# A change to a kernel

A Trainium2 kernel in raw Bass. Each change is traced through the code before it is run; then its result is given, and at the end why.

## The inputs

From the reference program:

~~~python
D_MODEL = 1024
BATCH = 1
SEQ = 512
DEPTH = 1
DEC_BATCH = 8
DEC_SEQ = 1
PAST_LEN = 4096
PAGE_SIZE = 128
D_MIX = D_MODEL
D_POOL = D_MIX // 4
D_CONV = D_MIX // 4
D_LRU = D_MIX // 2
D_IN = D_POOL + 2 * D_CONV + 2 * D_LRU
SPLITS = (D_POOL, D_POOL + D_CONV, D_POOL + 2 * D_CONV, D_POOL + 2 * D_CONV + D_LRU)
POOL_WINDOWS = (2, 4, 8, 16)
N_POOL_GROUPS = len(POOL_WINDOWS)
POOL_GROUP = D_POOL // N_POOL_GROUPS
POOL_BUF = max(POOL_WINDOWS) - 1
CONV_WIDTH = 31
CONV_BUF = CONV_WIDTH - 1
LRU_CONV_WIDTH = 4
LRU_BUF = LRU_CONV_WIDTH - 1
LRU_HEADS = 8
LRU_HEAD_DIM = D_LRU // LRU_HEADS
LRU_C = 8.0
N_EXPERTS = 32
TOP_K = 4
D_FF = D_MODEL
SWIGLU_ALPHA = 1.702
SWIGLU_LIMIT = 7.0
MOE_BLOCK = 128
RMS_EPS = 1e-6
LN_EPS = 1e-5
kernel_name = "hybrid_pool_conformer_rglru_moe_decoder_step"
~~~

The reference program's inputs, by name, type and shape:

~~~text
x_prompt: float32 [1, 512, 1024]
x_sample: float32 [8, 1, 1024]
state_pool: float32 [1, 8, 15, 256]
state_conv: float32 [1, 8, 30, 256]
state_lru_conv: float32 [1, 8, 3, 512]
state_lru_h: float32 [1, 8, 512]
c_prompt: float32 [1, 1024]
c_sample: float32 [8, 1024]
ada_w: float32 [1, 1024, 6144]
ada_b: float32 [1, 6144]
norm1_g: float32 [1, 1024]
w_in: float32 [1, 1024, 1792]
pool_w: float32 [1, 4, 64, 64]
pool_scale: float32 [1, 256]
conv_dw: float32 [1, 31, 256]
conv_b: float32 [1, 256]
conv_ln_g: float32 [1, 256]
conv_ln_b: float32 [1, 256]
lru_conv_w: float32 [1, 4, 512]
lru_conv_b: float32 [1, 512]
lru_wa: float32 [1, 8, 64, 64]
lru_ba: float32 [1, 512]
lru_wx: float32 [1, 8, 64, 64]
lru_bx: float32 [1, 512]
lru_lambda: float32 [1, 512]
w_out: float32 [1, 1024, 1024]
norm2_g: float32 [1, 1024]
router_w: float32 [1, 1024, 32]
router_b: float32 [1, 32]
moe_w_gate: float32 [1, 32, 1024, 1024]
moe_b_gate: float32 [1, 32, 1024]
moe_w_up: float32 [1, 32, 1024, 1024]
moe_b_up: float32 [1, 32, 1024]
moe_w_down: float32 [1, 32, 1024, 1024]
moe_b_down: float32 [1, 32, 1024]
final_g: float32 [1024]
~~~

## The kernel

This version passes the check below. Parts that the changes do not touch are left out, as marked.

~~~python
from contextlib import ExitStack
import concourse.bass as bass
from concourse import mybir
F32 = mybir.dt.float32
F32R = mybir.dt.float32r
I32 = mybir.dt.int32
U32 = mybir.dt.uint32
ALU = mybir.AluOpType
ACT = mybir.ActivationFunctionType
AX = mybir.AxisListType
P = 128
D = 1024
KC = D // P
SEQ, NB = 512, 8
TOK = SEQ + NB
TT = SEQ // P + 1
ROWS = [P] * (TT - 1) + [NB]
NC = NB + 1
D_POOL, D_CONV, D_LRU = 256, 256, 512
D_IN = D_POOL + 2 * D_CONV + 2 * D_LRU
PB, CB, LB = 15, 30, 3
CW, LW = 31, 4
E, K, DFF = 32, 4, 1024
K_PE = 2
XTRA = 16
TASKS = E + XTRA
CH = 2048
R_LO, R_HI = 8, 4
ADA_A = 8
WIN = D_IN // 256
ADA_B = 16
WOUT = 4
C_WIN, C_ADAB, C_WOUT = ADA_A, ADA_A + WIN, ADA_A + WIN + ADA_B
C_MOE = C_WOUT + WOUT
PER = 12
FIRST = 8
HI2 = 6
LO_POOL = (1, 4, 7, 10)
N_AT = 60
GLU_MAX = 6.99995324
USED0, LO0 = 16, 8
PRM_LOADS, BC_LOADS = 22, 9
WOUT_AT = {5: (0,), 6: (1, 2), 7: (3,)}
WIN_ORDER = [1, 2, 3, 4, 0, 5, 6]
RMS_EPS, LN_EPS = 1e-6, 1e-5
def trunk_program(nc, x_prompt, x_sample, state_pool, state_conv, state_lru_conv, state_lru_h, c_prompt, c_sample,
# ... lines 47 to 51 left out
    top = nc.sbuf_usable_end
    def place(start, *items):
        out, at = [], base + start
        for name, shape, dt in items:
            out.append(nc.alloc_sbuf_tensor_at(name, shape, dt, offset=at))
            n = 4
            for s in shape[1:]:
                n *= s
            at += -(-n // 32) * 32
        assert at <= top, (name, at, top)
        return out, at - base
    (w_lo, w_hi), X0 = place(0, ("w_lo", [P, R_LO, CH], F32R), ("w_hi", [P, R_HI, CH], F32R))
    (raw,), _ = place(0, ("raw", [P, R_LO, CH], F32))
    (ident, tri, ones, iota1, pmod, prmT, etab, bsel, cols, task_i, cT, tokv, wts, wfull, adab), XC = place(
        X0, ("ident", [P, P], F32), ("tri", [P, P], F32), ("ones", [P, P], F32), ("iota1", [P, P], F32),
        ("pmod", [P, P], F32), ("prmT", [P, 112], F32), ("etab", [P, TASKS + 2], F32), ("bsel", [12, 12, NC], F32),
        ("cols", [P, 64], F32), ("task_i", [1, 64], I32), ("cT", [P, KC, NC], F32), ("tokv", [P, TT, K], F32),
        ("wts", [P, TT, K], F32), ("wfull", [P, TT, E], F32), ("adab", [12, 512], F32))
    A0 = XC
    (hT_hi, hT_lo), W0 = place(A0, ("hT_hi", [P, KC, TOK], F32R), ("hT_lo", [P, KC, TOK], F32R))
    (oT, oS), OEND = place(A0, ("oT", [P, TT - 1, 2, KC, P], F32R), ("oS", [P, 2, KC, NB], F32R))
    assert OEND <= W0
    (bias_raw, scr1), _ = place(A0, ("bias_raw", [2 * E, 2 * DFF], F32), ("scr1", [P, D], F32))
    (W,), Z0 = place(W0, ("W", [P, 10, TOK], F32))
    (x1,), _ = place(W0, ("x1", [P, TT, D], F32))
    PW = PB + SEQ
    (tail,), _ = place(W0, ("tail", [38, 3 * 512], F32))
    (modA, cv, lr, ng, c_all, st_pool, st_conv, st_lru, st_h, hf, mT, hs), Z1 = place(
        Z0, ("modA", [NC, 2048], F32), ("cv", [35, D_CONV], F32), ("lr", [8, D_LRU], F32), ("ng", [1, D], F32),
        ("c_all", [NC, D], F32), ("st_pool", [NB * PB, D_POOL], F32),
        ("st_conv", [NB * PB, 2, D_CONV], F32), ("st_lru", [NB * LB, D_LRU], F32), ("st_h", [NB, D_LRU], F32),
        ("hf", [P, 2, TOK], F32), ("mT", [P, 2 * KC, NC], F32), ("hs", [P, KC, NB], F32))
    (u_pool, a_conv, v_conv, sg_conv, x_lru, g_lru), B0 = place(
        Z0, ("u_pool", [P, 2, PB + TOK], F32), ("a_conv", [P, 2, CB + TOK], F32), ("v_conv", [P, 2, TOK], F32),
        ("sg_conv", [P, 2, TOK], F32), ("x_lru", [P, 4, LB + TOK], F32), ("g_lru", [P, 4, TOK], F32))
    (bd_pool, bd_a, bd_x, modst, sT_conv, sT_pool, sT_lru, sT_h, h_tail, rc16,
# ... lines 88 to 94 left out
    (btab,), _ = place(B2, ("btab", [P, 2 * DFF], F32R))
# ... lines 96 to 116 left out
    (raw2,), _ = place(N0 + 4096, ("raw2", [P, 4, CH], F32))
# ... lines 118 to 127 left out
    mod_d = nc.dram_tensor("mod_scratch", (NC, 4 * D), F32).ap()
    x2_d = nc.dram_tensor("x2_scratch", (TT * P, D), F32).ap()
    h2_d = nc.dram_tensor("h2_scratch", (TOK, D), F32).ap()
    y_d = nc.dram_tensor("y_scratch", (TOK * K, D), F32).ap()
    ctx = ExitStack()
    with ctx:
        psum = ctx.enter_context(nc.psum_tensor("psum", [P, 8, 512], F32))
        bk = [psum[:, i, :] for i in range(8)]
        def pair(i):
            return psum[:, i:i + 2, 0:TOK // 2]
        def two(ap):
            return ap.rearrange("p (h n) -> p h n", h=2)
        def sem(name):
            return ctx.enter_context(nc.semaphore(name))
        raw_full = [sem(f"raw_full{i}") for i in range(R_LO)]
        hi_done, lo_done, chunk_used = sem("hi_done"), sem("lo_done"), sem("chunk_used")
# ... lines 144 to 160 left out
        pool_in, pool_ps, oT_done = sem("pool_in"), sem("pool_ps"), sem("oT_done")
# ... lines 162 to 164 left out
        x2_loaded, wo_ps, x2_done, x2_spill = sem("x2_loaded"), sem("wo_ps"), sem("x2_done"), sem("x2_spill")
        sd2_done, h2_ready, h2_spill, h2T_ps, h2T_done, logit_ps = (
            sem("sd2_done"), sem("h2_ready"), [sem("h2_spill0"), sem("h2_spill1")], sem("h2T_ps"), sem("h2T_done"), sem("logit_ps"))
        exp_in, exp_done, o_split, mu_ps, pp_done, slots_done, idx_ps, tables_done = (
            sem("exp_in"), sem("exp_done"), sem("o_split"), sem("mu_ps"), sem("pp_done"), sem("slots_done"),
            sem("idx_ps"), sem("tables_done"))
# ... lines 171 to 181 left out
        def cvp(row, m):
            return prmT[:, 35 * m + row:35 * m + row + 1]
        def lrp(row, m):
            return prmT[:, 70 + 8 * m + row:70 + 8 * m + row + 1]
        WO_BANK = (6, 4)
        N1G = 102
        EPS, LNEPS, SSQ, RSTD, SP8, SAVE, SSQ2, SD2, WCOL = 0, 1, 2, 8, 14, 30, 32, 44, 50
        def halves(ap):
            return ap.rearrange("p (k n) -> p k n", k=4)
        def wide(ap):
            return ap.rearrange("p (k n) -> p k n", k=KC)
        def z_wait(eng, z):
            if z % 2:
                eng.wait_ge(chunk_used, C_WIN + z // 2 + 1)
            else:
                eng.wait_ge(z_ps, z // 2 + 1)
        def split_no(c):
            return c - ADA_A if c < C_ADAB else c - ADA_A - ADA_B
        def hi_slot(c):
            return w_hi[:, split_no(c) % R_HI, :]
        def at(s, c):
            if isinstance(s, int):
                if c < 0:
                    return at(s - 1, c + PER)
                return USED0 + (c + 1 if s == 0 else PER * s - (PER - FIRST) + c + 1)
            return s * PER + (USED0 + c + 1 - (PER - FIRST))
        def last_at(n, c):
            return n * PER + (USED0 + c + 1 - PER)
        def lo_at(s, c):
            by_pool = sum(j <= c for j in LO_POOL)
            first = sum(j < FIRST for j in LO_POOL)
            if c in LO_POOL:
                return m_lop, by_pool if isinstance(s, int) and s == 0 else \
                    s * len(LO_POOL) + (first - len(LO_POOL) + by_pool)
            of = PER - len(LO_POOL)
            return m_lo, LO0 + c + 1 - by_pool if isinstance(s, int) and s == 0 else \
                s * of + (LO0 + FIRST - first - of + c + 1 - by_pool)
        def last_lo_at(n, c):
            sem_, count = lo_at(n, c)
            early = sum(j < FIRST for j in LO_POOL)
            return sem_, count - (early if c in LO_POOL else FIRST - early)
        def m_raw(c):
            return raw[:, c, :] if c < R_LO else raw2[:, c - R_LO, :]
        def m_wlo(c):
            return w_lo[:, c, :] if c < R_LO else w_lo2[:, c - R_LO, :]
        def m_whi(c):
            return w_hi[:, c % HI2, :] if c % HI2 < R_HI else w_hi2[:, c % HI2 - R_HI, :]
        def full(s, c):
            return s * 16 + 16 if c < FIRST else s * 16
        def tasks(eng, cycle):
            cycle(0)
            cycle(1)
            with eng.Fori(2, E) as s:
                cycle(s)
            eng.wait_ge(tables_done, 1)
            n = eng.value_load(task_i[0:1, N_AT:N_AT + 1], min_val=E, max_val=TASKS)
            with eng.Fori(E, TASKS) as s:
                with eng.If(s < n):
                    cycle(s)
            return n
        def wo_wait(eng, t):
            if t == TT - 1:
                eng.wait_ge(chunk_used, C_WOUT + WOUT)
            else:
                eng.wait_ge(wo_ps, t + 1)
        def o_parts(hl, kk):
            return oT[:, :, hl, kk, :], oS[:, hl, kk, :]
        def by_tile(ap):
            return ap[:, 0:SEQ].rearrange("p (t c) -> p t c", c=P), ap[:, SEQ:TOK]
        block = ctx.enter_context(nc.Block())
        @block.sync
        def _(sp):
            sp.dma_start(c_all[0:NB, :], c_sample).then_inc(c_loaded, 16)
            sp.dma_start(c_all[NB:NC, :], c_prompt).then_inc(c_loaded, 16)
            sp.dma_start(adab[:, :], ada_b[0].rearrange("(n c) -> n c", c=512)).then_inc(adab_loaded, 16)
            loads = [0]
            def load_p(dst, src):
                sp.dma_start(dst, src).then_inc(prm_loaded, 16)
                loads[0] += 1
            def small_loads():
                load_p(cv[0:CW, :], conv_dw[0])
                load_p(cv[31:32, :], conv_b)
# ... lines 264 to 283 left out
                assert loads[0] == PRM_LOADS
            def load(c, src):
                slot = c % R_LO
                if c >= R_LO:
                    sp.wait_ge(chunk_used, c - R_LO + 1)
                sp.dma_start(raw[:, slot, :].rearrange("p (k n) -> p k n", k=src.shape[1]), src)\
                    .then_inc(raw_full[slot], 16)
            ada = ada_w[0].rearrange("(k p) n -> p k n", p=P)
            win = w_in[0].rearrange("(k p) n -> p k n", p=P)
# ... lines 293 to 311 left out
            def rows_of(mat, e, j):
                if isinstance(e, int):
                    m = mat[0, e].rearrange("(k p) n -> p k n", p=P)
                else:
                    m = mat[0, bass.ds(e, 1)].rearrange("o (k p) n -> p (o k) n", p=P)
                return m[:, 2 * j:2 * j + 2, :]
            def m_load(c, src):
                sp.dma_start(m_raw(c).rearrange("p (k n) -> p k n", k=2), src).then_inc(m_full[c], 16)
            def gate_up(s, e):
                for c in range(FIRST):
                    if isinstance(s, int) and s == 0:
                        sp.wait_ge(chunk_used, C_MOE)
                    else:
                        sp.wait_ge(m_used, at(s, c - PER))
                    m_load(c, rows_of((moe_w_gate, moe_w_up)[c // 4], e, c % 4))
            def down(s, e):
                for c in range(FIRST, PER):
                    if isinstance(s, int) and s == 1:
                        sp.wait_ge(tables_done, 1)
                    else:
                        sp.wait_ge(m_used, at(s, c - PER))
                    m_load(c, rows_of(moe_w_down, e, c % 4))
# ... lines 334 to 375 left out
        def _(g):
            n_chain = [0]
            def link(ins):
                n_chain[0] += 1
                ins.then_inc(pool_chain, 1)
                g.wait_ge(pool_chain, n_chain[0])
            g.memset(bd_pool[:, :, :], 0.0)
# ... lines 383 to 420 left out
            A, B = v_conv, sg_conv
# ... lines 422 to 425 left out
            link(tt(A[:, :, 0:SEQ], u_pool[:, :, PB:PB + SEQ], u_pool[:, :, PB - 1:PB + SEQ - 1], ALU.add))
            def double(dst, src, q, m, w):
                link(g.tensor_copy(dst[q, m, 0:w], src[q, m, 0:w]))
                link(tt(dst[q, m, w:SEQ], src[q, m, w:SEQ], src[q, m, 0:SEQ - w], ALU.add))
# ... lines 430 to 432 left out
            double(A, B, all_, 1, 4)
            double(B, A, low_, 1, 8)
            for q, m, s in ((top_, 0, A), (low_, 0, B), (top_, 1, A), (low_, 1, B)):
                inv = cols[q, WCOL + m:WCOL + m + 1]
                link(tt(head[q, :], s[q, m, 0:16], rc16[q, m, :], ALU.mult))
                link(g.tensor_scalar(A[q, m, 0:SEQ], s[q, m, 0:SEQ], inv, None, ALU.mult))
                link(g.tensor_copy(A[q, m, 0:16], head[q, :]))
                link(g.tensor_scalar(A[q, m, SEQ:TOK], win_s[q, m, :], inv, None, ALU.mult))
                link(tt(A[q, m, :], A[q, m, :], u_pool[q, m, PB:PB + TOK], ALU.subtract))
            g.memset(head[:, :], 0.0).then_inc(pool_d_done, 1)
            def lru_out(m):
                j = m % 2
                g.wait_ge(mix_done, m + 2)
                g.wait_ge(z_ev, m + 9)
                link(tt(W[:, 4 + j, :], W[:, 2 + j, :], g_lru[:, m, :], ALU.mult))
                for o, w in zip(o_parts(0, 4 + m), by_tile(W[:, 4 + j, :])):
                    link(g.tensor_copy(o, w))
                for lo_, hi_, w in zip(o_parts(1, 4 + m), o_parts(0, 4 + m), by_tile(W[:, 4 + j, :])):
                    ins = tt(lo_, w, hi_.bitcast(F32), ALU.subtract)
                ins.then_inc(oT_done, 1)
            z_wait(g, 13)
            lru_out(0)
            lru_out(1)
            lru_out(2)
            lru_out(3)
            g.wait_ge(mod_out, 128)
            g.wait_ge(tail_ps, 1)
            g.wait_ge(o_split, 4)
            g.wait_ge(oT_done, 4)
            g.dma_start(x2[:, 0:TT - 1, :], x_prompt[0].rearrange("(t p) d -> p t d", p=P)).then_inc(x2_loaded, 16)
            g.dma_start(x2[0:NB, TT - 1, :], x_sample.rearrange("b s d -> (b s) d")).then_inc(x2_loaded, 16)
            for dst, src in ((g1b, 0), (sh2b, 1), (A2b, 2)):
                g.dma_start(dst[:, :], mod_d[NB:NC, src * D:(src + 1) * D].to_broadcast([P, D])).then_inc(bc_loaded, 16)
            for dst, src in ((g1s, 0), (sh2s, 1), (A2s, 2)):
                g.dma_start(dst[:, :], mod_d[0:NB, src * D:(src + 1) * D]).then_inc(bc_loaded, 16)
            g.dma_start(h2f[:, 0, :], norm2_g.to_broadcast([P, D])).then_inc(bc_loaded, 16)
            g.dma_start(rw[:, :, :], router_w[0].rearrange("(k p) e -> p k e", p=P)).then_inc(bc_loaded, 16)
            g.dma_start(rbb[:, :], router_b.to_broadcast([P, E])).then_inc(bc_loaded, 16)
            for t in range(TT):
                g.wait_ge(x2_done, 2 * t + 2)
                g.dma_start(x2_d[t * P:t * P + ROWS[t], :], x2[0:ROWS[t], t, :]).then_inc(x2_spill, 16)
            g.wait_ge(x2_spill, 16 * TT)
            g.wait_ge(h2_ready, TT)
            link(g.memset(xrow[:, :], 0.0))
            def lo(s, c, last=False):
                g.wait_ge(m_hi, last_at(s, c) if last else at(s, c))
                tt(m_wlo(c), m_raw(c), m_whi(c).bitcast(F32), ALU.subtract).then_inc(m_lop, 1)
            h2_last, y_last = g.to_reg(TOK - 1), g.to_reg(TOK * K - 1)
            def gather(i, count):
                at_ = slice(i, i + 1) if isinstance(i, int) else bass.ds(i, 1)
                g.tensor_copy(gcur[:, :], gidx[:, at_]).then_inc(cur_done, 1)
                g.wait_ge(cur_done, count)
                g.sem_inc(cur_set, 1)
                g.indirect_dma_start(
                    out=xrow[:, :], out_offset=None, in_=h2_d,
                    in_offset=bass.IndirectOffsetOnAxis(ap=gcur[:, 0:1], axis=0),
                    bounds_check=h2_last, oob_is_err=False).then_inc(x_rows, 16)
            def scatter(i, count):
                at_ = slice(i, i + 1) if isinstance(i, int) else bass.ds(i, 1)
                g.tensor_copy(scur[:, :], sidx[:, at_]).then_inc(cur_done, 1)
                g.wait_ge(cur_done, count)
                g.sem_inc(cur_set, 1)
                g.indirect_dma_start(
                    out=y_d, out_offset=bass.IndirectOffsetOnAxis(ap=scur[:, 0:1], axis=0), in_=yst[:, :],
                    in_offset=None, bounds_check=y_last, oob_is_err=False).then_inc(y_out, 16)
# ... lines 498 to 526 left out
        def _(act):
            ac = nc.scalar
            n_chain = [0]
            def link(ins):
                n_chain[0] += 1
                ins.then_inc(act_chain, 1)
                act.wait_ge(act_chain, n_chain[0])
            def hi(c):
                slot, use = c % R_LO, c // R_LO
                act.wait_ge(raw_full[slot], 16 * (use + 1))
                if split_no(c) >= R_HI:
                    before = c - R_HI if c < C_WOUT else c - R_HI - ADA_B
                    act.wait_ge(chunk_used, before + 1)
                ac.activation(hi_slot(c), raw[:, slot, :], ACT.Copy).then_inc(hi_done, 1)
            act.wait_ge(c_loaded, 32)
            ac.activation(modA[0:NC, 0:D], c_all[:, :], ACT.Sigmoid).then_inc(silu_done, 1)
            def small_parameters():
                act.wait_ge(prm_ps, 1)
                link(ac.activation(prmT[:, 0:110], bk[6][:, 0:110], ACT.Copy))
                act.wait_ge(st_ps, 1)
                ac.activation(sT_pool[:, :, :].rearrange("p a b -> p (a b)"), bk[5][:, 0:240], ACT.Copy)
                ac.activation(sT_lru[:, :, :].rearrange("p a b -> p (a b)"), bk[5][:, 240:336], ACT.Copy)
                ac.activation(sT_h[:, :, :].rearrange("p a b -> p (a b)"), bk[5][:, 336:368], ACT.Copy)
                link(ac.activation(sT_conv[:, :, :].rearrange("p a b -> p (a b)"), bk[7][:, 0:480], ACT.Copy))
                link(ac.activation(cols[:, SP8:SP8 + 4], prmT[:, 77:78 + 24:8], ACT.Abs))
                ac.activation(cols[:, SP8 + 4:SP8 + 8], cols[:, SP8:SP8 + 4], ACT.Exp, scale=-1.0).then_inc(prm_done, 1)
            def squares():
                act.wait_ge(x_loaded, 32)
                act.wait_ge(consts_done, 1)
                for t in range(TT):
                    link(ac.activation(scr1[0:ROWS[t], :], x1[0:ROWS[t], t, :], ACT.Square,
                                       accum_out=cols[0:ROWS[t], SSQ + t:SSQ + t + 1]))
                ac.activation(cols[:, RSTD:RSTD + TT], cols[:, SSQ:SSQ + TT], ACT.Sqrt, scale=1.0 / D,
                              bias=cols[:, EPS:EPS + 1]).then_inc(ss1_done, 1)
            for n in range(4):
                act.wait_ge(chunk_used, 2 * n + 2)
                if n == 0:
                    act.wait_ge(cT_done, 1)
# ... lines 565 to 580 left out
            def z_tile():
                z_wait(act, zi[0])
                zi[0] += 1
                return pair(2 * ((zi[0] - 1) % 2))
            def gates(m):
                j = m % 2
                act.wait_ge(gates_ps, m + 1)
                link(ac.activation(two(W[:, 2 + j, :]), pair(4), ACT.Sigmoid, bias=lrp(5, m)))
                ac.activation(two(W[:, 4 + j, :]), pair(6), ACT.Sigmoid, bias=lrp(6, m)).then_inc(gates_done, 1)
                ac.activation(W[:, 2 + j, :], W[:, 2 + j, :], ACT.Tanh, scale=cols[:, SP8 + m:SP8 + m + 1])\
                    .then_inc(lru_act, 1)
            def roots(m):
                act.wait_ge(lru_dve, m + 1)
                ac.activation(W[:, 2 + m % 2, :], W[:, 2 + m % 2, :], ACT.Sqrt, scale=4.0).then_inc(lru_sqrt, 1)
            for i in range(WIN):
                if i + 3 < WIN:
                    hi(C_WIN + i + 3)
                for j in range(2):
# ... lines 599 to 603 left out
                    if tile_ >= 10:
                        act.wait_ge(prm_done, 1)
                        ac.activation(two(g_lru[:, tile_ - 10, :]), src, ACT.Gelu_apprx_tanh).then_inc(z_ev, 1)
                    elif tile_ >= 6:
                        dst = x_lru[:, tile_ - 6, LB:LB + TOK]
                        ac.activation(two(dst), src, ACT.Copy).then_inc(z_ev, 1)
                    elif tile_ >= 4:
                        ac.activation(two(sg_conv[:, tile_ - 4, :]), src, ACT.Sigmoid).then_inc(z_ev, 1)
                    else:
                        ac.activation(two(v_conv[:, tile_ - 2, :]), src, ACT.Copy).then_inc(z_ev, 1)
                if i == 3:
                    gates(0)
# ... lines 616 to 620 left out
            for n in range(8):
                act.wait_ge(chunk_used, C_ADAB + 2 * n + 2)
                if n:
                    act.wait_ge(mod_out, 16 * n)
# ... lines 625 to 648 left out
                if n == 6:
                    act.wait_ge(oT_done, 4)
                    for m in range(2):
                        act.wait_ge(pool_ps, m + 1)
                        ac.activation(two(W[:, m, :]), pair(4 + 2 * m), ACT.Copy, scale=cvp(34, m))\
                            .then_inc(pool_in, 1)
            act.wait_ge(tail_ps, 1)
            act.wait_ge(o_split, 4)
            ac.activation(tail[0:23, 0:256], bk[0][0:23, 0:256], ACT.Copy)
            ac.activation(tail[0:38, 256:512], bk[0][0:38, 256:512], ACT.Copy)
# ... lines 659 to 661 left out
            for dst, src in ((pool_p[0, 0], tail[0:15, 0:256]), (pool_s[0, :, PB - 1, :], tail[15:23, 0:256]),
                             (conv_p[0, 0], tail[0:30, 256:512]), (conv_s[0, :, CB - 1, :], tail[30:38, 256:512]),
                             (lruc_p[0, 0], tail[0:3, 512:1024]), (lruc_s[0, :, LB - 1, :], tail[3:11, 512:1024]),
                             (lruh_p[0], tail[0:1, 1024:1536]), (lruh_s[0], tail[1:9, 1024:1536])):
                act.dma_start(dst, src).then_inc(tail_out, 16)
            def sq2(t, n):
                r = ROWS[t]
                act.wait_ge(x2_done, 2 * t + n + 1)
                link(ac.activation(bk[1][0:r, :], x2[0:r, t, 512 * n:512 * n + 512], ACT.Square,
                                   accum_out=cols[0:r, SSQ2 + 2 * t + n:SSQ2 + 2 * t + n + 1]))
# ... lines 672 to 687 left out
            def m_split(s, c, last=False):
                act.wait_ge(m_full[c], full(s, c))
                if last:
                    act.wait_ge(m_used, at(s, c - PER))
                elif not (isinstance(s, int) and s == 0 and c < HI2):
                    act.wait_ge(m_used, at(s, c) - HI2 if not (isinstance(s, int) and s == 1 and 2 <= c < HI2)
                                else at(0, c))
                ac.activation(m_whi(c), m_raw(c), ACT.Copy).then_inc(m_hi, 1)
            def x_even(i):
                act.wait_ge(xt_ps, i + 1)
                for h in range(2):
                    ac.activation(xg_hi[:, 4 * h:4 * h + 4, :].rearrange("p a b -> p (a b)"), bk[6 + h], ACT.Copy)\
                        .then_inc(xg_a, 1)
            def a_even(i):
                act.wait_ge(at_ps, i + 1)
                for h in range(2):
                    ac.activation(aT_hi[:, 4 * h:4 * h + 4, :].rearrange("p a b -> p (a b)"), bk[6 + h], ACT.Copy)\
                        .then_inc(aT_a, 1)
            def y_even(done, used):
                act.wait_ge(m_used, used)
                act.wait_ge(y_out, done)
                ac.activation(yst[:, 0:512], bk[4], ACT.Copy).then_inc(y_a, 1)
            def gated(s):
                act.wait_ge(m_used, at(s, 3))
                if not (isinstance(s, int) and s == 0):
                    act.wait_ge(act_done, s * 2)
                for h in range(2):
                    ac.activation(glu[:, 512 * h:512 * h + 512], bk[h], ACT.Gelu_apprx_sigmoid).then_inc(glu_done, 1)
# ... lines 716 to 752 left out
            def diagonals(t):
                r = ROWS[t]
                for j in range(K_PE):
                    ac.activation(diag[0:r, t % 2, j, 0:r], ident[0:r, 0:r], ACT.Copy, scale=wts[0:r, t, j:j + 1])\
                        .then_inc(diag_done, 1)
# ... lines 758 to 771 left out
        def _(dve):
            v = nc.vector
            n_chain = [0]
            def mark(ins):
                n_chain[0] += 1
                ins.then_inc(dve_chain, 1)
                return n_chain[0]
            def link(ins):
                dve.wait_ge(dve_chain, mark(ins))
            def lo(c):
                dve.wait_ge(hi_done, split_no(c) + 1)
                v.tensor_tensor(w_lo[:, c % R_LO, :], raw[:, c % R_LO, :], hi_slot(c).bitcast(F32),
                                ALU.subtract).then_inc(lo_done, 1)
            dve.wait_ge(silu_done, 1)
            v.tensor_tensor(c_all[:, :], c_all[:, :], modA[0:NC, 0:D], ALU.mult).then_inc(cT_ps, 1)
            dve.wait_ge(cT_ps, 2)
            src = bk[4][:, 0:KC * NC].rearrange("p (k c) -> p k c", k=KC)
            v.tensor_copy(cT[:, :, :], src).then_inc(cT_done, 1)
            dve.wait_ge(bias_loaded, 64)
            link(v.memset(btab[:, :].bitcast(F32), 0.0))
# ... lines 792 to 815 left out
            for k in range(KC):
                dve.wait_ge(h1_act, k + 1)
                link(v.tensor_copy(hT_hi[:, k, 0:SEQ], hf[:, k % 2, 0:SEQ]))
                v.tensor_tensor(hT_lo[:, k, 0:SEQ], hf[:, k % 2, 0:SEQ], hT_hi[:, k, 0:SEQ].bitcast(F32),
                                ALU.subtract).then_inc(hT_done, 1)
            u, w1, w2, w3 = (cols[:, SP8 + 4 * i:SP8 + 4 * i + 4] for i in (1, 2, 3, 0))
            link(v.tensor_scalar(w1, u, 2.0, None, ALU.add))
# ... lines 823 to 836 left out
            def short_conv(m):
                dve.wait_ge(z_ev, m + 5)
                if m >= 2:
                    dve.wait_ge(oT_done, m - 1)
                o = W[:, m % 2, :]
                S = sT_lru[:, m, :].rearrange("p (b r) -> p b r", b=NB)
                link(v.tensor_scalar(o[:, 0:SEQ], x_lru[:, m, 0:SEQ], lrp(0, m), lrp(4, m), ALU.mult, ALU.add))
                link(v.tensor_scalar(o[:, SEQ:TOK], S[:, :, 0], lrp(0, m), lrp(4, m), ALU.mult, ALU.add))
                for k in range(1, LW):
# ... lines 846 to 849 left out
                    if k < LW - 1:
                        link(ins)
                ins.then_inc(xc_done, 1)
            def before_root(m):
                xc, q, ii = (W[:, 2 * b + m % 2, :] for b in range(3))
                dve.wait_ge(lru_act, m + 1)
                dve.wait_ge(gates_done, m + 1)
                link(v.tensor_tensor(ii, ii, xc, ALU.mult))
                link(v.tensor_copy(cols[:, SAVE + m % 2:SAVE + m % 2 + 1], ii[:, 0:1]))
                k = mark(v.tensor_scalar(xc, q, 1.0, None, ALU.add))
                dve.wait_ge(dve_chain, k)
                v.reciprocal(xc, xc).then_inc(lru_dve, 1)
                dve.wait_ge(lru_dve, m + 1)
                link(v.tensor_tensor(ii, ii, xc, ALU.mult))
                link(v.tensor_scalar(xc, xc, 2.0, -1.0, ALU.mult, ALU.add))
            def after_root(m):
                xc, q, ii = (W[:, 2 * b + m % 2, :] for b in range(3))
                dve.wait_ge(lru_sqrt, m + 1)
                link(v.tensor_tensor(ii, ii, q, ALU.mult))
                link(v.tensor_copy(ii[:, 0:1], cols[:, SAVE + m % 2:SAVE + m % 2 + 1]))
                link(v.tensor_tensor_scan(q[:, 0:SEQ], xc[:, 0:SEQ], ii[:, 0:SEQ], 0.0, ALU.mult, ALU.add))
                link(v.tensor_tensor(q[:, SEQ:TOK], xc[:, SEQ:TOK], sT_h[:, m, :], ALU.mult))
                link(v.tensor_tensor(q[:, SEQ:TOK], q[:, SEQ:TOK], ii[:, SEQ:TOK], ALU.add))
                v.tensor_copy(h_tail[:, m, :], q[:, SEQ - 1:TOK]).then_inc(mix_done, 1)
            taps = [0]
            last = [0, 0]
            def conv_taps(n):
                for k in range(taps[0], min(taps[0] + n, CW)):
                    for m in range(2):
                        o = W[:, 6 + m, 0:SEQ]
                        if k == 0:
                            ins = v.tensor_scalar(o, a_conv[:, m, 0:SEQ], cvp(0, m), cvp(31, m), ALU.mult, ALU.add)
                        else:
                            dve.wait_ge(dve_chain, last[m])
                            ins = v.scalar_tensor_tensor(o, a_conv[:, m, k:k + SEQ], cvp(k, m), o, ALU.mult, ALU.add)
                        last[m] = mark(ins)
                taps[0] += n
            for i in range(WIN):
# ... lines 888 to 902 left out
                if i == 4:
                    for j in range(2):
                        z_wait(dve, 8 + j)
                        S = sT_pool[:, j, :].rearrange("p (b r) -> p b r", b=NB)
# ... lines 907 to 920 left out
            def conv_samples():
                for m in range(2):
                    S = sT_conv[:, m, :].rearrange("p (b r) -> p b r", b=NB)
                    wv = prmT[:, 35 * m:35 * m + CB].unsqueeze(1).to_broadcast([P, NB, CB])
                    tmp = W[:, 8, 0:NB * CB].rearrange("p (b r) -> p b r", b=NB)
                    o = W[:, 6 + m, SEQ:TOK]
                    link(v.tensor_tensor(tmp, S, wv, ALU.mult))
                    link(v.tensor_reduce(o, tmp, AX.X, ALU.add))
                    link(v.scalar_tensor_tensor(o, a_conv[:, m, CB + SEQ:CB + TOK], cvp(30, m), o, ALU.mult, ALU.add))
                    v.tensor_scalar(o, o, cvp(31, m), None, ALU.add).then_inc(conv_done, 1)
                    dve.wait_ge(conv_done, m + 1)
            def center():
                dve.wait_ge(mu_ps, 1)
                for m in range(2):
                    v.scalar_tensor_tensor(two(W[:, 6 + m, :]), pair(4), -1.0 / D_CONV, two(W[:, 6 + m, :]),
                                           ALU.mult, ALU.add).then_inc(centered, 1)
            def normalize():
                dve.wait_ge(centered, 2)
                dve.wait_ge(ln_sd, 1)
                link(v.reciprocal(W[:, 8, :], W[:, 8, :]))
                for m in range(2):
                    link(v.tensor_tensor(W[:, 6 + m, :], W[:, 6 + m, :], W[:, 8, :], ALU.mult))
                for m in range(2):
                    v.tensor_scalar(W[:, 6 + m, :], W[:, 6 + m, :], cvp(32, m), cvp(33, m), ALU.mult, ALU.add)\
                        .then_inc(ln_pre, 1)
            def o_split_of(kk, src):
                for o, w in zip(o_parts(0, kk), by_tile(src)):
                    link(v.tensor_copy(o, w))
                for lo_, hi_, w in zip(o_parts(1, kk), o_parts(0, kk), by_tile(src)):
                    ins = v.tensor_tensor(lo_, w, hi_.bitcast(F32), ALU.subtract)
                ins.then_inc(o_split, 1)
            def split_conv():
                for m in range(2):
                    dve.wait_ge(ln_sig, m + 1)
                    link(v.tensor_tensor(W[:, 6 + m, :], W[:, 6 + m, :], W[:, 8 + m, :], ALU.mult))
                    o_split_of(2 + m, W[:, 6 + m, :])
            def split_pool():
                for m in range(2):
                    dve.wait_ge(pool_in, m + 1)
                    o_split_of(m, W[:, m, :])
            for n in range(8):
                for i in WOUT_AT.get(n, ()):
                    lo(C_WOUT + i)
                if n == 0:
                    short_conv(2)
                    short_conv(3)
# ... lines 967 to 986 left out
            dve.wait_ge(bc_loaded, 16 * BC_LOADS)
            link(v.tensor_scalar(A2s[:, :], A2s[:, :], 1.0, None, ALU.add))
            link(v.tensor_scalar(A2b[:, :], A2b[:, :], 1.0, None, ALU.add))
            link(v.tensor_tensor(A2s[:, :], A2s[:, :], h2f[0:NB, 0, :], ALU.mult))
            link(v.tensor_tensor(A2b[:, :], A2b[:, :], h2f[:, 0, :], ALU.mult))
            for t in range(TT):
                r = ROWS[t]
                A2, sh2, g1 = (A2b, sh2b, g1b) if t < TT - 1 else (A2s, sh2s, g1s)
                hf2 = h2f[0:r, t % 2, :]
                if t >= 2:
                    dve.wait_ge(h2T_ps, t - 1)
                    dve.wait_ge(h2_spill[t % 2], 16 * (t // 2))
                wo_wait(dve, t)
                for n in range(2):
                    q = slice(512 * n, 512 * n + 512)
                    link(v.tensor_tensor(hf2[:, q], bk[WO_BANK[t % 2] + n][0:r, :], g1[0:r, q], ALU.mult))
                    v.tensor_tensor(x2[0:r, t, q], x2[0:r, t, q], hf2[:, q], ALU.add).then_inc(x2_done, 1)
                dve.wait_ge(x2_done, 2 * t + 2)
                sd = cols[0:r, SD2 + t:SD2 + t + 1]
                dve.wait_ge(sd2_done, t + 1)
                link(v.reciprocal(sd, sd))
                link(v.scalar_tensor_tensor(hf2, x2[0:r, t, :], sd, A2[0:r, :], ALU.mult, ALU.mult))
                v.tensor_tensor(hf2, hf2, sh2[0:r, :], ALU.add).then_inc(h2_ready, 1)
            dve.wait_ge(h2_ready, TT)
            link(v.memset(logit[:, :, :], 0.0))
            dve.wait_ge(logit_ps, TT)
            for t in range(TT):
                r = ROWS[t]
                link(v.tensor_tensor(logit[0:r, t, :], bk[0][0:r, E * t:E * t + E], rbb[0:r, :], ALU.add))
            for t in range(TT):
                link(v.max(v8[:, t, :], logit[:, t, :]))
# ... lines 1018 to 1088 left out
            def m_rest(s, c, last=False):
                dve.wait_ge(m_hi, last_at(s, c) if last else at(s, c))
                v.tensor_tensor(m_wlo(c), m_raw(c), m_whi(c).bitcast(F32), ALU.subtract).then_inc(m_lo, 1)
            def bias_rows(i):
                col = etab[:, i:i + 1] if isinstance(i, int) else etab[:, bass.ds(i, 1)]
                v.tensor_tensor(sel[:, :], pmod[:, :], col.to_broadcast([P, P]), ALU.is_equal).then_inc(sel_done, 1)
            def x_odd(i):
                for h in range(2):
                    dve.wait_ge(xg_a, i * 2 + (h + 1))
                    v.tensor_tensor(xg_lo[:, 4 * h:4 * h + 4, :].rearrange("p a b -> p (a b)"), bk[6 + h],
                                    xg_hi[:, 4 * h:4 * h + 4, :].rearrange("p a b -> p (a b)").bitcast(F32),
                                    ALU.subtract).then_inc(xg_d, 1)
            def a_odd(i1):
                for h in range(2):
                    dve.wait_ge(aT_a, i1 * 2 + (h + 1))
                    v.tensor_tensor(aT_lo[:, 4 * h:4 * h + 4, :].rearrange("p a b -> p (a b)"), bk[6 + h],
                                    aT_hi[:, 4 * h:4 * h + 4, :].rearrange("p a b -> p (a b)").bitcast(F32),
                                    ALU.subtract).then_inc(aT_d, 1)
            def y_odd(done, used):
                dve.wait_ge(m_used, used)
                dve.wait_ge(y_out, done)
                v.tensor_copy(yst[:, 512:D], bk[5]).then_inc(y_v, 1)
            def activate(s):
                dve.wait_ge(m_used, at(s, 7))
                for h in range(2):
                    v.tensor_scalar(ucl[:, 512 * h:512 * h + 512], bk[2 + h], 8.0, -6.0, ALU.min, ALU.max)\
                        .then_inc(u_done, 1)
                for h in range(2):
                    q = slice(512 * h, 512 * h + 512)
                    dve.wait_ge(u_done, s * 2 + (h + 1))
                    dve.wait_ge(glu_done, s * 2 + (h + 1))
                    v.scalar_tensor_tensor(actv[:, q], glu[:, q], GLU_MAX, ucl[:, q], ALU.min, ALU.mult)\
                        .then_inc(act_done, 1)
# ... lines 1122 to 1156 left out
            for t in range(TT):
                r, b = ROWS[t], t % 2
                g2 = g2b if t < TT - 1 else g2s
                A = acc[0:r, b, :]
# ... lines 1161 to 1181 left out
        def _(pe):
            mm = nc.tensor.matmul
            def three(out, lhi, llo, rhi, rlo, start, stop):
                mm(out, lhi, rhi, start=start, stop=False)
                mm(out, lhi, rlo, start=False, stop=False)
                return mm(out, llo, rhi, start=False, stop=stop)
            def turn(out, src, rows):
                return nc.tensor.transpose(out, src, ident[0:rows, 0:rows])
            pe.wait_ge(consts_done, 1)
# ... lines 1191 to 1194 left out
            def small_parameters():
# ... lines 1196 to 1212 left out
                last.then_inc(st_ps, 1)
            def chunk(c):
                pe.wait_ge(lo_done, split_no(c) + 1)
                return hi_slot(c), w_lo[:, c % R_LO, :]
            def ada_block(n, c):
# ... lines 1218 to 1225 left out
                for kh in range(2):
                    slot, use = (c + kh) % R_LO, (c + kh) // R_LO
                    pe.wait_ge(raw_full[slot], 16 * (use + 1))
                    for k in range(4):
                        last = mm(out, cT[:, 4 * kh + k, :], raw[:, slot, 512 * k:512 * k + 512], start=False,
                                  stop=(kh == 1 and k == 3))
                    last.then_inc(chunk_used, 1)
            pe.wait_ge(adab_loaded, 16)
            for n in range(4):
# ... lines 1235 to 1251 left out
            def z_tiles(i):
                whi, wlo = chunk(C_WIN + i)
                whi, wlo = wide(whi), wide(wlo)
                for j in range(2):
# ... lines 1256 to 1261 left out
                    for h in range(2):
                        out = psum[:, 2 * (z % 2) + h, 0:TOK // 2]
                        q = slice(TOK // 2 * h, TOK // 2 * h + TOK // 2)
                        for k in range(KC):
                            m = slice(P * j, P * j + P)
                            last = three(out, whi[:, k, m], wlo[:, k, m], hT_hi[:, k, q], hT_lo[:, k, q],
                                         k == 0, k == KC - 1)
                    last.then_inc(chunk_used if j else z_ps, 1)
            def channel_sums(b, w):
                for h in range(2):
                    q = slice(TOK // 2 * h, TOK // 2 * h + TOK // 2)
                    for m in range(2):
                        last = mm(psum[:, b + h, 0:TOK // 2], ones[:, :], W[:, w + m, q], start=(m == 0), stop=(m == 1))
                return last
            def gates(m):
                pe.wait_ge(xc_done, m + 1)
                if m:
                    pe.wait_ge(gates_done, m)
                for b, bd in ((4, bd_a), (6, bd_x)):
                    for h in range(2):
                        last = mm(psum[:, b + h, 0:TOK // 2], bd[:, m, :],
                                  W[:, m % 2, TOK // 2 * h:TOK // 2 * h + TOK // 2], start=True, stop=True)
                last.then_inc(gates_ps, 1)
            pe.wait_ge(hT_done, KC)
            for i in range(WIN):
                z_tiles(i)
# ... lines 1288 to 1322 left out
                last = turn(bk[2][0:9, m * P:m * P + P], h_tail[:, m, :], P)
            last.then_inc(tail_ps, 1)
            pe.wait_ge(o_split, 4)
            pe.wait_ge(oT_done, 4)
            pe.wait_ge(pool_in, 2)
            def project_out(t):
                r = ROWS[t]
                if t >= 2:
                    pe.wait_ge(x2_done, 2 * (t - 2) + 2)
                for n in range(2):
                    for kh in range(2):
                        whi, wlo = chunk(C_WOUT + 2 * n + kh)
                        for k in range(4):
                            q = slice(512 * k, 512 * k + 512)
                            kk = 4 * kh + k
                            ohi, olo = ((oT[:, t, hl, kk, :] for hl in range(2)) if t < TT - 1 else
                                        (oS[:, hl, kk, :] for hl in range(2)))
                            last = three(bk[WO_BANK[t % 2] + n][0:r, :], ohi, olo, whi[:, q], wlo[:, q],
                                         kk == 0, kk == KC - 1)
                        if t == TT - 1:
                            last.then_inc(chunk_used, 1)
                if t < TT - 1:
                    last.then_inc(wo_ps, 1)
            def turn_h(t):
                r = ROWS[t]
                pe.wait_ge(h2_ready, t + 1)
                if t:
                    pe.wait_ge(h2T_done, t)
                else:
                    pe.wait_ge(tail_read, 1)
                for k in range(KC):
                    last = turn(psum[:, 2 + k // 4, (k % 4) * P:(k % 4) * P + r], h2f[0:r, t % 2, k * P:k * P + P], r)
                last.then_inc(h2T_ps, 1)
            def router(t):
                r = ROWS[t]
                pe.wait_ge(h2T_done, t + 1)
                for k in range(KC):
                    last = mm(bk[0][0:r, E * t:E * t + E], h2T[:, k, 0:r], rw[:, k, :], start=(k == 0),
                              stop=(k == KC - 1))
                last.then_inc(logit_ps, 1)
            project_out(0)
            for t in range(1, TT):
                project_out(t)
                if t >= 2:
                    router(t - 2)
                turn_h(t - 1)
            router(TT - 2)
            turn_h(TT - 1)
            router(TT - 1)
            pe.wait_ge(pp_done, 1)
            for t in range(TT):
                for b in range(t):
                    mm(bk[5][:, E * t:E * t + E], ones[:, :], mask[:, b, :], start=(b == 0), stop=False)
                mm(bk[5][:, E * t:E * t + E], tri[:, :], mask[:, t, :], start=(t == 0), stop=True)
            for b in range(TT):
                last = mm(bk[5][:, E * TT:E * TT + E], ones[:, :], mask[:, b, :], start=(b == 0), stop=(b == TT - 1))
            last.then_inc(pp_done, 1)
            pe.wait_ge(slots_done, 1)
# ... lines 1381 to 1383 left out
            last.then_inc(idx_ps, 1)
            def turn_rows(src, done):
                for k in range(KC):
                    last = turn(bk[6 + k // 4][:, (k % 4) * P:(k % 4) * P + P], src[:, k * P:k * P + P], P)
                last.then_inc(done, 1)
            def products(s, c, b, lhi, llo, opens, closes, last=False):
# ... lines 1390 to 1398 left out
                for kk in range(2):
                    for n in range(2):
                        w = slice(D * kk + 512 * n, D * kk + 512 * n + 512)
                        ins = mm(bk[b + n], lhi[:, 2 * j + kk, :], m_wlo(c)[:, w], start=False,
                                 stop=closes and j == 3 and kk == 1)
                ins.then_inc(m_used, 1)
            def project(s, mat):
                for n in range(2):
                    mm(bk[2 * mat + n], sel[:, :], btab[:, DFF * mat + 512 * n:DFF * mat + 512 * n + 512],
                       start=True, stop=False)
                for c in range(4 * mat, 4 * mat + 4):
                    products(s, c, 2 * mat, xg_hi, xg_lo, False, True)
            def down(s, last=False):
                for c in range(FIRST, PER):
                    products(s, c, 4, aT_hi, aT_lo, True, True, last)
# ... lines 1414 to 1463 left out
_INS = ["x_prompt", "x_sample", "state_pool", "state_conv", "state_lru_conv", "state_lru_h", "c_prompt", "c_sample",
# ... lines 1465 to 1468 left out
_OUTS = [(1, SEQ, D), (NB, 1, D), (1, 1, PB, D_POOL), (1, 1, CB, D_CONV), (1, 1, LB, D_LRU), (1, 1, D_LRU),
         (1, NB, PB, D_POOL), (1, NB, CB, D_CONV), (1, NB, LB, D_LRU), (1, NB, D_LRU)]
def kernel(**inputs):
# ... lines 1472 to 1476 left out
    for name in _INS:
        a = np.ascontiguousarray(inputs[name])
        arrays[f"in_{name}"] = a
        args.append(nc.dram_tensor(f"in_{name}", a.shape, F32, kind="ExternalInput").ap())
    for i, shape in enumerate(_OUTS):
        args.append(nc.dram_tensor(f"out_{i}", shape, F32, kind="ExternalOutput").ap())
# ... lines 1483 to 1486 left out
~~~

## The check

Each version is built for the chip and then run in the instruction-level simulator with its race detector on. The run must end, and the outputs must be finite and agree with the reference within bounds. A version can fail by a data race, a semaphore race, a deadlock, NaN or inf, wrong values, a read of memory that it has not written, or a refusal by the build. The simulator fills memory that was never written with NaN and refuses most reads of bytes that still belong to an earlier tile.

## Change 1, to the kernel above

~~~diff
--- before.py
+++ after.py
@@ -69,7 +69,7 @@
         ("wts", [P, TT, K], F32), ("wfull", [P, TT, E], F32), ("adab", [12, 512], F32))
     A0 = XC
     (hT_hi, hT_lo), W0 = place(A0, ("hT_hi", [P, KC, TOK], F32R), ("hT_lo", [P, KC, TOK], F32R))
-    (oT, oS), OEND = place(A0, ("oT", [P, TT - 1, 2, KC, P], F32R), ("oS", [P, 2, KC, NB], F32R))
+    (oT, oS, _), OEND = place(A0, ("oT", [P, TT - 1, 2, KC, P], F32R), ("oS", [P, KC, NB], F32), ("oS_pad", [P, KC, NB], F32))
     assert OEND <= W0
     (bias_raw, scr1), _ = place(A0, ("bias_raw", [2 * E, 2 * DFF], F32), ("scr1", [P, D], F32))
     (W,), Z0 = place(W0, ("W", [P, 10, TOK], F32))
@@ -244,8 +244,6 @@
                 eng.wait_ge(chunk_used, C_WOUT + WOUT)
             else:
                 eng.wait_ge(wo_ps, t + 1)
-        def o_parts(hl, kk):
-            return oT[:, :, hl, kk, :], oS[:, hl, kk, :]
         def by_tile(ap):
             return ap[:, 0:SEQ].rearrange("p (t c) -> p t c", c=P), ap[:, SEQ:TOK]
         block = ctx.enter_context(nc.Block())
@@ -445,11 +443,10 @@
                 g.wait_ge(mix_done, m + 2)
                 g.wait_ge(z_ev, m + 9)
                 link(tt(W[:, 4 + j, :], W[:, 2 + j, :], g_lru[:, m, :], ALU.mult))
-                for o, w in zip(o_parts(0, 4 + m), by_tile(W[:, 4 + j, :])):
-                    link(g.tensor_copy(o, w))
-                for lo_, hi_, w in zip(o_parts(1, 4 + m), o_parts(0, 4 + m), by_tile(W[:, 4 + j, :])):
-                    ins = tt(lo_, w, hi_.bitcast(F32), ALU.subtract)
-                ins.then_inc(oT_done, 1)
+                rows, samples = by_tile(W[:, 4 + j, :])
+                link(g.tensor_copy(oT[:, :, 0, 4 + m, :], rows))
+                link(g.tensor_copy(oS[:, 4 + m, :], samples))
+                tt(oT[:, :, 1, 4 + m, :], rows, oT[:, :, 0, 4 + m, :].bitcast(F32), ALU.subtract).then_inc(oT_done, 1)
             z_wait(g, 13)
             lru_out(0)
             lru_out(1)
@@ -944,11 +941,11 @@
                     v.tensor_scalar(W[:, 6 + m, :], W[:, 6 + m, :], cvp(32, m), cvp(33, m), ALU.mult, ALU.add)\
                         .then_inc(ln_pre, 1)
             def o_split_of(kk, src):
-                for o, w in zip(o_parts(0, kk), by_tile(src)):
-                    link(v.tensor_copy(o, w))
-                for lo_, hi_, w in zip(o_parts(1, kk), o_parts(0, kk), by_tile(src)):
-                    ins = v.tensor_tensor(lo_, w, hi_.bitcast(F32), ALU.subtract)
-                ins.then_inc(o_split, 1)
+                rows, samples = by_tile(src)
+                link(v.tensor_copy(oT[:, :, 0, kk, :], rows))
+                link(v.tensor_copy(oS[:, kk, :], samples))
+                v.tensor_tensor(oT[:, :, 1, kk, :], rows, oT[:, :, 0, kk, :].bitcast(F32), ALU.subtract)\
+                    .then_inc(o_split, 1)
             def split_conv():
                 for m in range(2):
                     dve.wait_ge(ln_sig, m + 1)
@@ -999,7 +996,13 @@
                 wo_wait(dve, t)
                 for n in range(2):
                     q = slice(512 * n, 512 * n + 512)
-                    link(v.tensor_tensor(hf2[:, q], bk[WO_BANK[t % 2] + n][0:r, :], g1[0:r, q], ALU.mult))
+                    if t < TT - 1:
+                        link(v.tensor_tensor(hf2[:, q], bk[WO_BANK[t % 2] + n][0:r, :], g1[0:r, q], ALU.mult))
+                    else:
+                        for j in (2 * n, 2 * n + 1):
+                            q4 = slice(256 * j, 256 * j + 256)
+                            link(v.tensor_tensor(hf2[:, q4], bk[WO_BANK[0]][32 * j:32 * j + NB, 0:256], g1[0:r, q4],
+                                                 ALU.mult))
                     v.tensor_tensor(x2[0:r, t, q], x2[0:r, t, q], hf2[:, q], ALU.add).then_inc(x2_done, 1)
                 dve.wait_ge(x2_done, 2 * t + 2)
                 sd = cols[0:r, SD2 + t:SD2 + t + 1]
@@ -1335,14 +1338,22 @@
                         for k in range(4):
                             q = slice(512 * k, 512 * k + 512)
                             kk = 4 * kh + k
-                            ohi, olo = ((oT[:, t, hl, kk, :] for hl in range(2)) if t < TT - 1 else
-                                        (oS[:, hl, kk, :] for hl in range(2)))
+                            ohi, olo = oT[:, t, 0, kk, :], oT[:, t, 1, kk, :]
                             last = three(bk[WO_BANK[t % 2] + n][0:r, :], ohi, olo, whi[:, q], wlo[:, q],
                                          kk == 0, kk == KC - 1)
-                        if t == TT - 1:
-                            last.then_inc(chunk_used, 1)
-                if t < TT - 1:
-                    last.then_inc(wo_ps, 1)
+                last.then_inc(wo_ps, 1)
+            def project_samples():
+                pe.wait_ge(x2_done, 2 * (TT - 3) + 2)
+                for kk in range(KC):
+                    parts = [chunk(C_WOUT + 2 * n + kk // 4) for n in range(2)]
+                    for hl in range(2):
+                        for j in range(4):
+                            q = 512 * (kk % 4) + 256 * (j % 2)
+                            last = mm(bk[WO_BANK[0]][32 * j:32 * j + NB, 0:256], oS[:, kk, :],
+                                      parts[j // 2][hl][:, q:q + 256].bitcast(F32),
+                                      start=(kk == 0 and hl == 0), stop=(kk == KC - 1 and hl == 1))
+                            if kk == KC - 1 and hl == 1:
+                                last.then_inc(chunk_used, 1)
             def turn_h(t):
                 r = ROWS[t]
                 pe.wait_ge(h2_ready, t + 1)
@@ -1362,7 +1373,10 @@
                 last.then_inc(logit_ps, 1)
             project_out(0)
             for t in range(1, TT):
-                project_out(t)
+                if t < TT - 1:
+                    project_out(t)
+                else:
+                    project_samples()
                 if t >= 2:
                     router(t - 2)
                 turn_h(t - 1)
~~~

### Trace

1. The hunks, in order.
- Placement: `oS` becomes `[P, KC, NB]` F32, followed by `oS_pad` of the same shape, bound to `_`.
- `o_parts` is removed.
- GpSimd `lru_out`: copies into `oT` hi and `oS`, one subtract into `oT` lo, increments `oT_done`.
- VectorE `o_split_of`: the same shape, increments `o_split`.
- VectorE x2 loop, `t == 4`: reads bank 6 at partitions `32*j:32*j+8`, columns 0:256.
- TensorE `project_out`: always `oT`, always increments `wo_ps`. New `project_samples`: fp32 matmuls into four quadrants of bank 6, increments `chunk_used`.
- Call site: `project_samples()` for `t == 4`.

2. Space. Old `oS`: 2·8·8·4 = 512 bytes. New: 256 + 256 = 512. `OEND` is unchanged: 32768 + 512 = 33280, equal to `hT_hi` + `hT_lo` = 2·8·520·4 = 33280, so the assert holds with equality. `_` is rebound by the next `place` and never read.

3. Is `o_parts` still called? Its printed callers were `lru_out` and `o_split_of`, both rewritten; `project_out` indexed `oS` directly, and that line is gone. `project_out` now runs for t = 0..3 only, matching dim 1 of `oT` (size 4).

4. Who writes `oS`, and is the write complete at the read? VectorE writes kk = 0, 1 (`split_pool`) and 2, 3 (`split_conv`); GpSimd writes kk = 4..7. All eight are covered. Each copy is inside `link`, so the engine waits for the copy's completion before issuing the subtract that carries `oT_done` or `o_split`. TensorE waits `o_split >= 4` and `oT_done >= 4` before `project_out(0)`. The subtract reads `oT` hi after its linked copy. The new `oS` bytes are the first 256 of the old range, written at the same program points, so the overlay on `hT_lo` keeps its earlier waits. `W` slot reuse: in `lru_out` the read of `samples` finishes before the increment that `short_conv` and ScalarE wait on. Counts stay one per call.

5. Semaphore counts. C_WIN = 8, C_ADAB = 15, C_WOUT = 31, C_MOE = 35. Before: `chunk_used` rose from 31 to 35 over four (n, kh) pairs at t = 4. Now: four increments, at kk = 7, hl = 1, j = 0..3, again 31 to 35. `wo_ps` gets 4 increments, for t = 0..3, as `wo_wait` needs. Does any wait use 32, 33 or 34, whose meaning has changed? `load` waits `c - R_LO + 1`, at most 27 for c = 34. `hi` waits `c - R_HI - ADA_B + 1`, at most 15. ScalarE's loop waits `C_ADAB + 2n + 2`, at most 31. `wo_wait` and `gate_up` wait 35. No printed wait falls between. The Trainium skill, "TensorE: Matmul & The Clock Gate", states that matmuls start and end in program order, so 35 means every read of `w_hi`, `w_lo` and `oS` by these matmuls is done before `gate_up` loads over `raw`. Lines 293 to 311 and 334 to 375 are left out.

6. Weight indexing. In `project_out`, chunk `C_WOUT + 2n + kh` at columns `512k:512k+512` holds row block kk = 4kh + k for output columns 512n.. . New code: `parts[n]` is chunk `31 + 2n + kk//4`, `q = 512*(kk%4) + 256*(j%2)`, n = j//2.
- kk = 0, j = 0: chunk 31, columns 0:256, output 0:256.
- kk = 3, j = 1: chunk 31, columns 1792:2048, output 256:512.
- kk = 4, j = 2: chunk 34? `31 + 2 + 1` = 34, columns 0:256, output 512:768, block kh = 1, k = 0. Matches.
- kk = 7, j = 3: chunk 34, columns 1792:2048, output 768:1024, within CH = 2048.
Quadrant j therefore holds output columns 256j.., and VectorE pairs it with `q4 = 256j:256j+256` of `g1s` and `hf2`. The sum is oS·whi + oS·wlo with full fp32 `oS`, which loses no term against `three`. The `lo_done` waits in `chunk` (counts 8 to 11) were met during `project_out(0)`. Slots: `w_lo` 7, 0, 1, 2 and `w_hi` 3, 0, 1, 2, all distinct and resident.

7. Four open groups in bank 6: does one `start=True` wipe another? At kk = 0, hl = 0 each j starts its group at partition 32j with M = 8. The Trainium skill, "PSUM — Partial Sum Buffer", states that the zero region is the bank times the quadrants written, and that groups in different quadrants of one bank are independent. M = 8 from partition 0, 32, 64, 96 writes one quadrant each. The page's warning, shared quadrants, does not apply: each group owns one. Each has 16 matmuls, first with start, last with stop. All four use rows 0:128, so these are column tiles, not the different row tiles that collide.

8. Bank 6 before the write. t = 2 used banks 6 and 7; VectorE's last read of bank 6 is the linked multiply at t = 2, n = 0, and `x2_done` reaches 6 after n = 1. `project_samples` waits `2*(TT-3)+2` = 6, equal to the old `2*(t-2)+2` at t = 4. Covered.

9. Bank 6 after the write. VectorE reads only after `chunk_used >= 35`, when all four groups are closed. It reads partitions 32j:32j+8, columns 0:256, all written. The next printed writers of bank 6 are `turn_rows` in the expert phase, after `h2_ready` 5 has gated `turn_h(4)`. Ordered. Neighbours on VectorE: each new multiply is linked, so the add into `x2` sees both halves; `hf2` for t = 4 is still guarded by `h2T_ps` and `h2_spill`. `x2_done` ends at 10.

10. Legality of the matmul. Both operands are F32: `oS` natively, weights by `.bitcast(F32)`. `ada_block` already prints an F32 by F32 matmul of `cT` and `raw`. N = 256 is within one bank. The output start 32j is the column tile position, one of 0/32/64/96 as the tensor engine rules give. Had the operands stayed float32r, the full column group would be forced; the cast and the F32 `oS` avoid that. Whether an fp32 matmul at column position 96 has a further limit, the Trainium skill does not say; its 4×4 tiling measurement supports the position itself. The bitcast view reads the bytes written by `hi` and `lo`, same address, and VectorE already reads `hi_slot` through that view.

11. Legality of the VectorE read. One input in PSUM starting at partition 32j, one SBUF input `g1s` at partition 0, output at partition 0. The Trainium skill, "VectorE: DVE Perf Modes", says the back end compares start partitions of the SBUF inputs only, and the hang needs two SBUF inputs in different quadrants. With a single SBUF input neither triggers; its model of held instructions allows differing start quadrants per memory. Eight partitions from a quadrant start stay inside it.

12. Deadlock. `project_samples` waits on `x2_done` 6, which needs `wo_ps` 3 and `h2T_ps` 1, both issued earlier by TensorE (`turn_h(0)` at t = 1). The wait graph is the old one.

13. Weighing. Counts, indices and orderings agree. The riskiest new access is the interleaved accumulation in four quadrants of bank 6 with the cross-quadrant VectorE read, closed by per-quadrant `start` and by `eng.wait_ge(chunk_used, C_WOUT + WOUT)`. The residual risk is a refusal of the fp32 column-tiled matmul or of the shifted partition read. The version is expected to pass.

Verdict before the run: it passes the check (chance of passing: 70 in 100).

### Result

The version passed the check. It also gave the right result on a Trainium2 chip.

## Why change 1 passed

A near version read memory that it had not written, or went out of bounds:

~~~text
RuntimeError: Attempt to read data for sbuf tensor raw_51 (id: 8) accessed memory that's potentially conflicting with
  - w_lo_49 (line 56, 
~~~

From that version to this one:

~~~diff
--- before.py
+++ after.py
@@ -1346,11 +1346,13 @@
                 pe.wait_ge(x2_done, 2 * (TT - 3) + 2)
                 for kk in range(KC):
-                    for j in range(4):
-                        slot = (C_WOUT + 2 * (j // 2) + kk // 4) % R_LO
-                        q = 512 * (kk % 4) + 256 * (j % 2)
-                        last = mm(bk[WO_BANK[0]][32 * j:32 * j + NB, 0:256], oS[:, kk, :], raw[:, slot, q:q + 256],
-                                  start=(kk == 0), stop=(kk == KC - 1))
-                        if kk == KC - 1:
-                            last.then_inc(chunk_used, 1)
+                    parts = [chunk(C_WOUT + 2 * n + kk // 4) for n in range(2)]
+                    for hl in range(2):
+                        for j in range(4):
+                            q = 512 * (kk % 4) + 256 * (j % 2)
+                            last = mm(bk[WO_BANK[0]][32 * j:32 * j + NB, 0:256], oS[:, kk, :],
+                                      parts[j // 2][hl][:, q:q + 256].bitcast(F32),
+                                      start=(kk == 0 and hl == 0), stop=(kk == KC - 1 and hl == 1))
+                            if kk == KC - 1 and hl == 1:
+                                last.then_inc(chunk_used, 1)
             def turn_h(t):
                 r = ROWS[t]
~~~

The easiest place to break is the moving operand of `project_samples`. `raw` is placed at offset 0 over `w_lo`, and VectorE's `lo(c)` writes `w_lo[:, c % R_LO, :]` over `raw[:, c % R_LO, :]`. Once a chunk is split, its slot holds only the low part, under the name `w_lo`; the full weight is the sum of `hi_slot(c)` and `w_lo`. The rule comes from the code: after `lo(c)`, chunk c is read only through the pair that `chunk(c)` returns.

The near version read `raw[:, slot, q:q + 256]` for chunks 31 to 34, slots 7, 0, 1, 2. The message names that pair of tensors: a read of `raw_51` conflicting with `w_lo_49`. It prints no instruction, but the two versions differ only in `project_samples`, whose matmul is the one read of `raw` that the diff removes, so that matmul is the reader. On a chip it would multiply `oS` by the residual alone and give wrong sums (not run).

The line that keeps this version right is `parts = [chunk(C_WOUT + 2 * n + kk // 4) for n in range(2)]`, with the `hl` loop adding both halves, 16 matmuls per quadrant. `ada_block` also reads `raw`, but no printed `lo(c)` call covers its chunks, so the slot still holds what the DMA wrote.

The trace in hindsight. The forecast was right. Step 6 decided it: the sum is oS·whi plus oS·wlo, taken from `chunk`, with slots 7, 0, 1, 2 and 3, 0, 1, 2 recounted; step 10 added that the bitcast view reads the bytes written by `hi` and `lo`. The trace touched the overlay of `raw` and `w_lo` only in step 5, for the loads of `gate_up`; it did not note that `lo(c)` overwrites the `raw` slot. The chip run settles both doubts of step 13: the fp32 matmul at partition 96 and the partition-shifted PSUM read build and give right values. Step 4's callers of `split_pool` and `split_conv`, step 5's search for waits on 32 to 34, and step 9's later writers of bank 6 rested partly on left-out lines.

To carry over. When a change adds a reader of a weight slot in a kernel that overlays tensors at one offset and splits them in place, find the last writer of those bytes and the name it writes under: after the split the slot holds the low part, so the reader needs both halves.
